# One whole-expert gate/up weight load per half, with the eight-way column reordering of x1 and its staging buffer

A Trainium2 kernel in raw Bass, reviewed for correctness before it was run.

## The reference

~~~python
import math
import jax, jax.numpy as jnp
from jax import lax
import numpy as np
D_MODEL = 1024
BATCH = 1
SEQ = 256
DEPTH = 1
HEAD_DIM = 64
N_DIFF_HEADS = D_MODEL // HEAD_DIM // 2
DIFF_QK_DIM = HEAD_DIM // 2
N_DIL_HEADS = D_MODEL // HEAD_DIM // 2
N_HEADS_TOTAL = N_DIFF_HEADS + N_DIL_HEADS
MIX_WIDTH = N_HEADS_TOTAL * HEAD_DIM
DIL_PATTERNS = ((128, 1), (512, 4), (2048, 16))
Q_BLOCK = 128
N_EXPERTS = 32
TOP_K = 4
D_FF = D_MODEL
SWIGLU_LIMIT = 7.0
SWIGLU_ALPHA = 1.702
MOE_BLOCK = 256
NORM_EPS = 1e-5
DIFF_Q_COLS = N_DIFF_HEADS * 2 * DIFF_QK_DIM
DIFF_K_COLS = N_DIFF_HEADS * 2 * DIFF_QK_DIM
DIFF_V_COLS = N_DIFF_HEADS * HEAD_DIM
DIL_Q_COLS = N_DIL_HEADS * HEAD_DIM
DIL_K_COLS = N_DIL_HEADS * HEAD_DIM
DIL_V_COLS = N_DIL_HEADS * HEAD_DIM
IN_COLS = DIFF_Q_COLS + DIFF_K_COLS + DIFF_V_COLS + DIL_Q_COLS + DIL_K_COLS + DIL_V_COLS
kernel_name = "hybrid_diffattn_dilated_moe_block"
def rms_norm(x, w):
    xf = x.astype(jnp.float32)
    y = xf * lax.rsqrt(jnp.mean(xf * xf, axis=-1, keepdims=True) + NORM_EPS)
    return (y * w.astype(jnp.float32)).astype(x.dtype)
def alibi_slopes(n):
    return jnp.exp2(-8.0 * jnp.arange(1, n + 1, dtype=jnp.float32) / n)
def diff_attention(q, k, v, slopes, lam):
    S = q.shape[1]
    scale = DIFF_QK_DIM ** -0.5
    outs = []
    for i in range(S // Q_BLOCK):
        q0 = i * Q_BLOCK
        kend = q0 + Q_BLOCK
        qb, kb, vb = q[:, q0:kend], k[:, :kend], v[:, :kend]
        s = jnp.einsum('bqhmd,bkhmd->bhmqk', qb, kb,
                       preferred_element_type=jnp.float32) * scale
        dist = (q0 + jnp.arange(Q_BLOCK))[:, None] - jnp.arange(kend)[None, :]
        s = s - slopes[None, :, None, None, None] * dist.astype(jnp.float32)
        s = jnp.where(dist >= 0, s, -jnp.inf)
        p = jax.nn.softmax(s, axis=-1)
        pd = p[:, :, 0] - lam * p[:, :, 1]
        outs.append(jnp.einsum('bhqk,bkhd->bqhd', pd.astype(v.dtype), vb))
    return jnp.concatenate(outs, axis=1)
def dilated_pattern(q, k, v, slopes, window, dilation):
    B, S, H, Dh = q.shape
    L = S // dilation
    W = window // dilation
    nb = -(-L // W)
    Lp = nb * W
    N = B * dilation
    def to_sub(t):
        t = t.reshape(B, L, dilation, H, Dh).transpose(0, 2, 1, 3, 4).reshape(N, L, H, Dh)
        return jnp.pad(t, ((0, 0), (0, Lp - L), (0, 0), (0, 0)))
    qs, ks, vs = to_sub(q), to_sub(k), to_sub(v)
    qb = qs.reshape(N, nb, W, H, Dh)
    def kv_blocks(t):
        prev = jnp.pad(t, ((0, 0), (W, 0), (0, 0), (0, 0)))[:, :Lp].reshape(N, nb, W, H, Dh)
        cur = t.reshape(N, nb, W, H, Dh)
        return jnp.concatenate([prev, cur], axis=2)
    kb, vb = kv_blocks(ks), kv_blocks(vs)
    s = jnp.einsum('nbqhd,nbkhd->nbhqk', qb, kb,
                   preferred_element_type=jnp.float32) * (Dh ** -0.5)
    dist = jnp.arange(W)[:, None] - jnp.arange(2 * W)[None, :] + W
    kpos = (jnp.arange(nb) * W - W)[:, None] + jnp.arange(2 * W)[None, :]
    valid = ((dist >= 0) & (dist <= W))[None, :, :] & (kpos >= 0)[:, None, :]
    s = s - slopes[None, None, :, None, None] * (dist * dilation).astype(jnp.float32)
    s = jnp.where(valid[None, :, None, :, :], s, -jnp.inf)
    lse = jax.nn.logsumexp(s, axis=-1)
    p = jnp.exp(s - lse[..., None])
    o = jnp.einsum('nbhqk,nbkhd->nbqhd', p.astype(v.dtype), vb)
    o = o.reshape(N, Lp, H, Dh)[:, :L]
    o = o.reshape(B, dilation, L, H, Dh).transpose(0, 2, 1, 3, 4).reshape(B, S, H, Dh)
    lse = lse.transpose(0, 1, 3, 2).reshape(N, Lp, H)[:, :L]
    lse = lse.reshape(B, dilation, L, H).transpose(0, 2, 1, 3).reshape(B, S, H)
    return o, lse
def dilated_attention(q, k, v, slopes):
    outs, lses = [], []
    for window, dilation in DIL_PATTERNS:
        o, l = dilated_pattern(q, k, v, slopes, window, dilation)
        outs.append(o)
        lses.append(l)
    wts = jax.nn.softmax(jnp.stack(lses, axis=0), axis=0)
    o = jnp.sum(wts[..., None] * jnp.stack(outs, axis=0).astype(jnp.float32), axis=0)
    return o.astype(q.dtype)
def moe_ffn(h, router_w, router_b, w_gate_up, b_gate_up, w_down, b_down):
    Bb, S, D = h.shape
    T = Bb * S
    xf = h.reshape(T, D)
    logits = (xf @ router_w + router_b).astype(jnp.float32)
    top_v, top_i = lax.top_k(logits, TOP_K)
    gates = jax.nn.softmax(top_v, axis=-1)
    flat_e = top_i.reshape(-1)
    flat_t = jnp.arange(T * TOP_K, dtype=jnp.int32) // TOP_K
    flat_g = gates.reshape(-1)
    order = jnp.argsort(flat_e)
    se = flat_e[order]
    counts = jnp.bincount(flat_e, length=N_EXPERTS)
    starts = jnp.cumsum(counts) - counts
    pcounts = (counts + MOE_BLOCK - 1) // MOE_BLOCK * MOE_BLOCK
    pends = jnp.cumsum(pcounts)
    pstarts = pends - pcounts
    dest = pstarts[se] + jnp.arange(T * TOP_K) - starts[se]
    n_blocks = -(-(T * TOP_K + N_EXPERTS * (MOE_BLOCK - 1)) // MOE_BLOCK)
    R = n_blocks * MOE_BLOCK
    row_tok = jnp.full((R,), T, dtype=jnp.int32).at[dest].set(flat_t[order])
    row_gate = jnp.zeros((R,), dtype=h.dtype).at[dest].set(flat_g[order].astype(h.dtype))
    block_e = jnp.minimum(jnp.searchsorted(pends, jnp.arange(n_blocks) * MOE_BLOCK, side='right'),
                          N_EXPERTS - 1)
    x_pad = jnp.concatenate([xf, jnp.zeros((1, D), xf.dtype)], axis=0)
    def expert_block(args):
        tok, g, e = args
        xb = x_pad[tok]
        gu = xb @ w_gate_up[e] + b_gate_up[e]
        gate, up = gu[:, :D_FF], gu[:, D_FF:]
        gate = jnp.minimum(gate, SWIGLU_LIMIT)
        up = jnp.clip(up, -SWIGLU_LIMIT, SWIGLU_LIMIT)
        act = (up + 1.0) * (gate * jax.nn.sigmoid(SWIGLU_ALPHA * gate))
        return (act @ w_down[e] + b_down[e]) * g[:, None]
    out_rows = lax.map(expert_block, (row_tok.reshape(n_blocks, MOE_BLOCK),
                                      row_gate.reshape(n_blocks, MOE_BLOCK), block_e))
    y = jax.ops.segment_sum(out_rows.reshape(R, D), row_tok, num_segments=T + 1)[:T]
    return y.reshape(Bb, S, D)
def setup_inputs(seed: int = 0) -> dict:
    key = jax.random.key(seed)
    ks = jax.random.split(key, 18)
    f32 = jnp.float32
    nrm = lambda k, shape, scale: jax.random.normal(k, shape, f32) * scale
    return {
        "x": nrm(ks[0], (BATCH, SEQ, D_MODEL), 1.0),
        "attn_norm_w": 1.0 + nrm(ks[1], (DEPTH, D_MODEL), 0.02),
        "w_in": nrm(ks[2], (DEPTH, D_MODEL, IN_COLS), D_MODEL ** -0.5),
        "diff_lambda_q1": nrm(ks[3], (DEPTH, DIFF_QK_DIM), 0.1),
        "diff_lambda_k1": nrm(ks[4], (DEPTH, DIFF_QK_DIM), 0.1),
        "diff_lambda_q2": nrm(ks[5], (DEPTH, DIFF_QK_DIM), 0.1),
        "diff_lambda_k2": nrm(ks[6], (DEPTH, DIFF_QK_DIM), 0.1),
        "diff_subln_w": 1.0 + nrm(ks[7], (DEPTH, HEAD_DIM), 0.02),
        "w_out": nrm(ks[8], (DEPTH, MIX_WIDTH, D_MODEL), MIX_WIDTH ** -0.5),
        "ffn_norm_w": 1.0 + nrm(ks[9], (DEPTH, D_MODEL), 0.02),
        "router_w": nrm(ks[10], (DEPTH, D_MODEL, N_EXPERTS), D_MODEL ** -0.5),
        "router_b": nrm(ks[11], (DEPTH, N_EXPERTS), 0.01),
        "w_gate_up": nrm(ks[12], (DEPTH, N_EXPERTS, D_MODEL, 2 * D_FF), D_MODEL ** -0.5),
        "b_gate_up": nrm(ks[13], (DEPTH, N_EXPERTS, 2 * D_FF), 0.01),
        "w_down": nrm(ks[14], (DEPTH, N_EXPERTS, D_FF, D_MODEL), D_FF ** -0.5),
        "b_down": nrm(ks[15], (DEPTH, N_EXPERTS, D_MODEL), 0.01),
        "final_norm_w": 1.0 + nrm(ks[16], (D_MODEL,), 0.02),
    }
def reference(x, attn_norm_w, w_in, diff_lambda_q1, diff_lambda_k1, diff_lambda_q2,
              diff_lambda_k2, diff_subln_w, w_out, ffn_norm_w, router_w, router_b,
              w_gate_up, b_gate_up, w_down, b_down, final_norm_w):
    B, S, _ = x.shape
    slopes = alibi_slopes(N_HEADS_TOTAL)
    diff_slopes = slopes[0::2]
    dil_slopes = slopes[1::2]
    split_at = list(np.cumsum([DIFF_Q_COLS, DIFF_K_COLS, DIFF_V_COLS,
                               DIL_Q_COLS, DIL_K_COLS])[:])
    for l in range(DEPTH):
        h = rms_norm(x, attn_norm_w[l])
        proj = h @ w_in[l]
        dq, dk, dv, lq, lk, lv = jnp.split(proj, split_at, axis=-1)
        dq = dq.reshape(B, S, N_DIFF_HEADS, 2, DIFF_QK_DIM)
        dk = dk.reshape(B, S, N_DIFF_HEADS, 2, DIFF_QK_DIM)
        dv = dv.reshape(B, S, N_DIFF_HEADS, HEAD_DIM)
        lam_init = 0.8 - 0.6 * math.exp(-0.3 * l)
        lam = (jnp.exp(jnp.sum(diff_lambda_q1[l] * diff_lambda_k1[l]).astype(jnp.float32))
               - jnp.exp(jnp.sum(diff_lambda_q2[l] * diff_lambda_k2[l]).astype(jnp.float32))
               + lam_init)
        o_diff = diff_attention(dq, dk, dv, diff_slopes, lam)
        o_diff = rms_norm(o_diff, diff_subln_w[l]) * (1.0 - lam_init)
        lq = lq.reshape(B, S, N_DIL_HEADS, HEAD_DIM)
        lk = lk.reshape(B, S, N_DIL_HEADS, HEAD_DIM)
        lv = lv.reshape(B, S, N_DIL_HEADS, HEAD_DIM)
        o_dil = dilated_attention(lq, lk, lv, dil_slopes)
        mix = jnp.concatenate([o_diff.reshape(B, S, DIFF_V_COLS),
                               o_dil.reshape(B, S, DIL_V_COLS)], axis=-1)
        x = x + mix @ w_out[l]
        x = x + moe_ffn(rms_norm(x, ffn_norm_w[l]), router_w[l], router_b[l],
                        w_gate_up[l], b_gate_up[l], w_down[l], b_down[l])
    return rms_norm(x, final_norm_w)
_drawn_inputs = setup_inputs
def setup_inputs(seed=0):
    import zlib
    import numpy as np
    out = dict(_drawn_inputs(seed))
    spreads = {}
    factors = {'b_gate_up': 8.0, 'b_down': 8.0, 'final_norm_w': 2.858}
    for name, (base, spread) in spreads.items():
        noise = np.random.default_rng([zlib.crc32(name.encode()), seed]).standard_normal(out[name].shape)
        drawn = base * np.exp(spread * noise) if base else spread * noise
        out[name] = __import__('jax').numpy.asarray(drawn.astype(out[name].dtype))
    for name, factor in factors.items():
        out[name] = (out[name] * factor).astype(out[name].dtype)
    return out
~~~

## The kernel before

This version passed the check below.

Parts that the change does not touch are left out, as marked.

~~~python
import numpy as np
import concourse.bass as bass
from concourse import mybir
from concourse.alu_op_type import AluOpType as ALU
from contextlib import ExitStack
F32 = mybir.dt.float32
I32 = mybir.dt.int32
U32 = mybir.dt.uint32
BF16 = mybir.dt.bfloat16
ACT = mybir.ActivationFunctionType
AX = mybir.AxisListType
P = 128
T, D = 256, 1024
TT = T // P
KT = D // P
HD = 64
NH = 8
DK = HD // 2
EPS = 1e-5
LAM_INIT = 0.8 - 0.6
NE, TOPK, FF = 32, 4, 1024
LIMIT, ALPHA = 7.0, 1.702
CAP = 64
PAIRS = NE // 2
ROUNDS = T // CAP
SLOPES = [2.0 ** (-8.0 * (i + 1) / (2 * NH)) for i in range(2 * NH)]
FAR = 1e30
WS = 2048
GUN, DNN = 8, 2
FIRST = 3
SCRATCH = 256
EXTRA = 3
def moe_block(nc, x, attn_norm_w, w_in, lq1, lk1, lq2, lk2, subln_w, w_out, ffn_norm_w, router_w, router_b,
              w_gate_up, b_gate_up, w_down, b_down, final_norm_w, out):
    ctx = ExitStack()
    with ctx:
        def sb(name, shape, dt=F32):
            return ctx.enter_context(nc.sbuf_tensor(name, shape, dt))
        def sem(name):
            return ctx.enter_context(nc.semaphore(name))
        gu_ring = sb("gu_ring", [P, 2 * GUN, WS])
        dn_ring = sb("dn_ring", [P, 2 * DNN, WS])
        xres = sb("xres", [P, TT, D])
        mixed = sb("mixed", [P, 2 * WS + 2048 + 7424])
        hmix = mixed[:, 2 * WS:2 * WS + 2048].rearrange("p (a d) -> p a d", a=TT)
        shared = mixed[:, 2 * WS + 2048:2 * WS + 2048 + 7424]
        dn_odd = mixed[:, 0:4 * WS].rearrange("p (s c) -> p s c", s=4)
        dn_whole = [dn_ring[:, :, :], dn_odd]
        dn_slot = [dn_ring[:, 0:2, :], dn_ring[:, 2:4, :], dn_odd[:, 0:2, :], dn_odd[:, 2:4, :]]
        posm = sb("posm", [P, TT, 2 + NE * ROUNDS + 2])
        gates = sb("gates", [P, TT, NE + 1])
        ident = sb("ident", [P, P])
        iota = sb("iota", [P, CAP])
        prm = sb("prm", [P, 17])
        rb = sb("rb", [P, NE])
        ffn_p = sb("ffn_p", [P, KT])
        ffn_4 = prm[:, 0:KT]
        st = sb("st", [P, 64])
        more_rounds = sb("more_rounds", [P, 1], I32)
        hT = gu_ring[:, 12, :].rearrange("p (k t) -> p k t", k=KT)
        qkT = gu_ring[:, 13:15, :].rearrange("p s (m t) -> p (s m) t", t=T)
        vS = gu_ring[:, 15, :].rearrange("p (a c) -> p a c", a=TT)
        NB = 2 * FF + D
        dn_flat = dn_ring[:, :, :].rearrange("p s c -> p (s c)")
        bias_rows, bias_rest = dn_flat[:, 0:NB], dn_flat[:, 2 * WS:2 * WS + NB]
        def part(a, n):
            return shared[:, a:a + n]
        mixT = part(0, 2048).rearrange("p (k t) -> p k t", k=KT)
        x1T = [part(3584, 1024).rearrange("p (k t) -> p k t", k=KT)] * TT
# ... lines 70 to 89 left out
        logits = part(2624, TT * NE).rearrange("p (a e) -> p a e", a=TT)
        slot0 = part(2688, TT * NE).rearrange("p (a e) -> p a e", a=TT)
        logitsT = part(3072, T)
        iota_1 = part(2848, CAP)
        iota_e = part(2752, NE)
        top_v = part(2784, 16).rearrange("p (a k) -> p a k", a=TT)
        top_i = part(2800, 16).bitcast(U32).rearrange("p (a k) -> p a k", a=TT)
        top_f = part(2816, 16).rearrange("p (a k) -> p a k", a=TT)
        top_e = part(2832, 16).rearrange("p (a k) -> p a k", a=TT)
        xg = part(3584, 1024).rearrange("p (k n) -> p k n", k=KT)
        up_t = act_t = part(2560, 512)
        sig_t = actT = part(2048, 512)
        combT = part(3328, 256)
        yrow = part(4608, 512)
        sel = part(5248, 256).rearrange("p (a e n) -> p a e n", a=TT, e=2)
        selg = part(5504, 256).rearrange("p (a e n) -> p a e n", a=TT, e=2)
        bias_sel = [part(5760 + CAP // 2 * i, CAP // 2).bitcast(BF16) for i in range(2)]
        expert_of = part(5824, NE + 1)
        psum = ctx.enter_context(nc.psum_tensor("psum", [P, 8, 512], F32))
        bank = [psum[:, i, :] for i in range(8)]
        x_in = [sem(f"x_in{i}") for i in range(TT)]
        prm_in = sem("prm_in")
        small_in = sem("small_in")
        bias_in = sem("bias_in")
        rw_in = sem("rw_in")
        ffn_in = sem("ffn_in")
        w_in_first = [sem(f"w_in_first{i}") for i in range(2)]
        w_in_in = [sem(f"w_in_in{i}") for i in range(12)]
        w_out_in = [sem(f"w_out_in{i}") for i in range(4)]
        gu_in = [sem(f"gu_in{i}") for i in range(GUN)]
        gu_wide = [sem(f"gu_wide{i}") for i in range(4)]
        dn_wide = [sem(f"dn_wide{i}") for i in range(2)]
        x1_copied = sem("x1_copied")
        x1_turned = sem("x1_turned")
        dn_in = [sem(f"dn_in{i}") for i in range(4)]
        fw_in = sem("fw_in")
        gu_tail = [sem(f"gu_tail{i}") for i in range(5)]
        dn_tail = [sem(f"dn_tail{i}") for i in range(5)]
        gate_done = sem("gate_done")
        out_done = sem("out_done")
        pool_step = sem("pool_step")
        tables = sem("tables")
        tri_made = sem("tri_made")
# ... lines 133 to 207 left out
        TURN_AT = {4: 0, 6: 1, 8: 2, 10: 3}
        PAIR_AT = {11: 4, 13: 5, 15: 6}
        DQK, DV = range(2)
        EQ, EK, EV = range(3)
        HALVES = [(c, h, k) for c in (EQ, EK, EV) for h in range(2) for k in range(KT)]
        FILLED = (0, 0, 8, 14, 20, 26, 32, 36, 42, 48)
        OUT = {9: [(0, 1), (0, 0)], 10: [(1, 0)], 11: [(2, 0)], 12: [(3, 0)], 13: [(1, 1)], 14: [(4, 0)], 15: [(5, 0)]}
        block = ctx.enter_context(nc.Block())
        @block.sync
        def _(sp):
            xv = x.rearrange(tok, p=P)
            for a in range(TT):
                sp.dma_start(xres[:, a, :], xv[:, a, :]).then_inc(x_in[a], 16)
            w_in_v = w_in.rearrange("o (k p) c -> p (o k) c", p=P)
            for k in range(2):
                sp.dma_start(gu_ring[:, 0, D * k:D * (k + 1)], w_in_v[:, k, 0:D]).then_inc(w_in_first[k], 16)
            for g in range(3):
                if g == 1:
                    for q in range(3):
                        rows = bias_rows[NE * q:NE * (q + 1), :]
                        sp.dma_start(rows[:, 0:2 * FF], b_gate_up[0, :, :]).then_inc(bias_in, 16)
                        sp.dma_start(rows[:, 2 * FF:NB], b_down[0, :, :]).then_inc(bias_in, 16)
                    for i, v in enumerate((lq1, lk1, lq2, lk2)):
                        sp.dma_start(lam_rows[:, i, :], v.broadcast_to([P, DK])).then_inc(small_in, 16)
                    sp.dma_start(rb[:, :], router_b.broadcast_to([P, NE])).then_inc(small_in, 16)
                for q in range(g == 0, 4):
                    s = 4 * g + q
                    sp.dma_start(gu_ring[:, s, :].rearrange("p (k c) -> p k c", k=2),
                                 w_in_v[:, 2 * q:2 * q + 2, D * g:D * (g + 1)]).then_inc(w_in_in[s], 16)
            w_out_v = w_out.rearrange("o (k p) c -> p (o k) c", p=P)
            gu_v = w_gate_up[0, :, :, :].rearrange("e (q p j) c -> p e q (j c)", p=P, j=2)
            gu_v4 = w_gate_up[0, :, :, :].rearrange("e (q p j) c -> p e q (j c)", p=P, j=4)
            dn_v = w_down[0, :, :, :].rearrange("e (p q k) c -> p e q (k c)", p=P, k=4)
            dn_v8 = w_down[0, :, :, :].rearrange("e (p k) c -> p e (k c)", p=P)
            def load_gu(e, half, q):
                s = 4 * half + q
                w = gu_v[:, e, q, :] if e < 4 else gu_v4[:, e, q // 2, 2 * WS * (q % 2):2 * WS * (q % 2 + 1)]
                sp.dma_start(gu_ring[:, 2 * s:2 * s + 2, :].rearrange("p j c -> p (j c)"), w).then_inc(gu_in[s], 16)
            def load_wide(e, half, q):
                r = GUN * half + 4 * q
                sp.dma_start(gu_ring[:, r:r + 4, :].rearrange("p (e j) c -> p e (j c)", e=1),
                             gu_v4[:, bass.ds(e, 1), q, :]).then_inc(gu_wide[2 * half + q], 16)
            def load_dn(e, half, q):
                slot = 2 * half + q
                sp.dma_start(dn_slot[slot].rearrange("p (e j) c -> p e (j c)", e=1),
                             dn_v[:, bass.ds(e, 1), q, :]).then_inc(dn_in[slot], 16)
            for s in range(GUN):
                if s == 2:
                    load_dn(1, 1, 0)
                    sp.wait_ge(bias_split, 1)
                    for q in range(4):
                        sp.dma_start(dn_ring[:, q, :].rearrange("p (k c) -> p k c", k=2),
                                     w_out_v[:, 2 * q:2 * q + 2, :]).then_inc(w_out_in[q], 16)
                if s < 6:
                    sp.wait_ge((dqk_used, eq_used, ev_used)[s // 2], 2 * (s % 2) + 2)
                elif s == 6:
                    sp.wait_ge(ev_used, 4)
                    sp.wait_ge(scores_done, NH)
                else:
                    sp.wait_ge(scores_done, 2 * NH)
                    sp.wait_ge(pv_done, NH)
# ... lines 269 to 272 left out
            sp.wait_ge(w_out_used, 9)
            sp.dma_start(dn_ring[:, 2, :], dn_v[:, 0, 1, 0:WS]).then_inc(dn_in[1], 16)
            sp.wait_ge(x1_done, 2 * TT)
            sp.dma_start(dn_ring[:, 3, :], dn_v[:, 0, 1, WS:2 * WS]).then_inc(dn_in[1], 16)
            sp.wait_ge(sq_done, 1 + TT)
            load_dn(1, 1, 1)
            def gu(e, chunks=range(4)):
                for q in chunks:
                    sp.wait_ge(gu_used, GUN * (e // 2 - 1) + (4 * (e % 2) + q + 1) + EXTRA)
                    load_gu(e, e % 2, q)
            def dn(e):
                for q in range(DNN):
                    sp.wait_ge(dn_used, 2 * (e - 2) + q + 1)
                    load_dn(e, e % 2, q)
            def gu_part(e, k, value):
                sp.wait_ge(gu_used, value)
                sp.dma_start(gu_ring[:, k, :], gu_v[:, e, k // 2, WS * (k % 2):WS * (k % 2 + 1)]).then_inc(gu_in[k // 2], 16)
            for k in range(6):
                gu_part(2, k, k + 1)
            sp.wait_ge(gu_used, 7)
            load_gu(2, 0, 3)
            sp.wait_ge(rounds_ready, 1)
            more = sp.value_load(more_rounds[0:1, 0:1], min_val=0, max_val=ROUNDS - 1)
            gu(3)
            dn(2)
            dn(3)
            gu(4)
            dn(4)
            gu(5)
            dn(5)
            def load_gu_half(j, e, half):
                for q in range(2):
                    sp.wait_ge(gu_used, j * GUN + (4 * half + 2 * q + 2 - GUN + EXTRA))
                    load_wide(e + half, half, q)
            def load_dn_both(j, e, half):
                for q in range(DNN):
                    sp.wait_ge(dn_used, j * (2 * DNN) + (DNN * half + q + 1 - 2 * DNN))
                    load_dn(e + half, half, q)
            def load_dn_wide(j, e, half):
                sp.wait_ge(dn_used, j * (2 * DNN) + (DNN * half - DNN))
                sp.dma_start(dn_whole[half].rearrange("p (e s) c -> p e (s c)", e=1),
                             dn_v8[:, bass.ds(e + half, 1), :]).then_inc(dn_wide[half], 16)
            with sp.Fori(0, more * PAIRS + (PAIRS - FIRST - 2)) as i:
                j = i + FIRST
                e = (j % PAIRS) * 2
                for half in range(2):
                    load_gu_half(j, e, half)
                    load_dn_wide(j, e, half)
            def load_gu_late(j, e, half, chunks=range(4)):
                for q in chunks:
                    sp.wait_ge(gu_used, j * GUN + (4 * half + q + 1 - GUN + EXTRA))
                    load_gu(e + half, half, q)
            j = more * PAIRS + (PAIRS - 2)
            for half in range(2):
                load_gu_late(j, NE - 4, half)
                load_dn_both(j, NE - 4, half)
            j = more * PAIRS + (PAIRS - 1)
            load_gu_late(j, NE - 2, 0)
            load_dn_both(j, NE - 2, 0)
            load_gu_late(j, NE - 2, 1, range(2))
            last4 = gu_v4[:, NE - 1, 1, :].rearrange("p (j c) -> p j c", j=4)
            sp.wait_ge(gu_used, j * GUN - 1 + EXTRA)
            sp.dma_start(gu_ring[:, 12, :], last4[:, 0, :]).then_inc(gu_tail[0], 16)
            sp.dma_start(gu_ring[:, 13, :], last4[:, 1, :]).then_inc(gu_tail[1], 16)
            sp.wait_ge(gu_used, j * GUN + EXTRA)
            sp.dma_start(gu_ring[:, 14, :], last4[:, 2, :]).then_inc(gu_tail[2], 16)
            sp.dma_start(gu_ring[:, 15, 0:FF], last4[:, 3, 0:FF]).then_inc(gu_tail[3], 16)
            sp.dma_start(gu_ring[:, 15, FF:WS], last4[:, 3, FF:WS]).then_inc(gu_tail[4], 16)
            sp.wait_ge(dn_used, j * (2 * DNN))
            sp.dma_start(dn_odd[:, 0, :], dn_v[:, NE - 1, 0, 0:WS]).then_inc(dn_tail[0], 16)
            sp.dma_start(dn_odd[:, 1, :], dn_v[:, NE - 1, 0, WS:2 * WS]).then_inc(dn_tail[1], 16)
            sp.dma_start(dn_odd[:, 2, :], dn_v[:, NE - 1, 1, 0:WS]).then_inc(dn_tail[2], 16)
            sp.dma_start(dn_odd[:, 3, 0:D], dn_v[:, NE - 1, 1, WS:WS + D]).then_inc(dn_tail[3], 16)
            sp.dma_start(dn_odd[:, 3, D:WS], dn_v[:, NE - 1, 1, WS + D:2 * WS]).then_inc(dn_tail[4], 16)
            sp.wait_ge(gu_used, j * GUN + EXTRA + 1)
            sp.dma_start(gu_ring[:, 0, 0:D], final_norm_w.rearrange("(a d) -> a d", a=1).broadcast_to([P, D]))\
                .then_inc(fw_in, 16)
            out_v = out.rearrange(tok, p=P)
# ... lines 351 to 403 left out
        def _(act):
            act.dma_start(prm_rows[0:8, :], attn_norm_w.rearrange("o (k p) -> (o k) p", p=P)).then_inc(prm_in, 16)
            act.dma_start(prm_rows[8:16, :], ffn_norm_w.rearrange("o (k p) -> (o k) p", p=P)).then_inc(prm_in, 16)
            def squares(a):
                return nc.scalar.activation(hmix[:, a, :], xres[:, a, :], ACT.Square, accum_out=st[:, a:a + 1])
# ... lines 409 to 411 left out
            for b, turned in ((0, KT + 2), (2, KT + 6)):
# ... lines 413 to 418 left out
                for k in (2 * b, 2 * b + 1):
                    nc.scalar.activation(hT[:, k, :], bank[4 + b][:, T * (k % 2):T * (k % 2 + 1)], ACT.Copy,
                                         scale=prm[:, k:k + 1]).then_inc(hT_ready_a, 1)
            act.wait_ge(lam_sum, 1)
            nc.scalar.activation(st[:, 6:8], st[:, 4:6], ACT.Exp).then_inc(lam_exp, 1)
            for i in range(2):
                act.dma_start(prm[HD * i:HD * (i + 1), 16:17], subln_w.rearrange("o d -> d o")).then_inc(sub_in, 16)
            def keep_v(done, n, b0, c0):
                act.wait_ge(done, n)
# ... lines 428 to 443 left out
            def turn_probs(g):
# ... lines 445 to 447 left out
                elif g >= 1:
                    act.wait_ge(pv_done, min(g, NH))
                nc.scalar.activation(probsT[g % 2 if g >= NH else 0], bank[6][:, 0:384], ACT.Copy).then_inc(probsT_ready, 1)
            def keep_pv(g):
                act.wait_ge(pv_done, g + 1)
                nc.scalar.activation(hmix[:, :, HD * g:HD * (g + 1)],
                                     bank[7][:, 0:P].rearrange("p (a d) -> p a d", a=TT), ACT.Copy).then_inc(pv_read, 1)
            def keep_mixT(kt):
                act.wait_ge(mixT_done, kt + 1)
# ... lines 457 to 462 left out
            for g in range(2 * NH + 1):
# ... lines 464 to 477 left out
                if g == NH:
                    act.wait_ge(scores_read, NH)
                    act.dma_start(rw, router_w.rearrange("o (k p) e -> p (o k) e", p=P)).then_inc(rw_in, 16)
                    act.dma_start(ffn_p[:, :].rearrange("p (q j) -> p q j", j=2),
                                  ffn_norm_w.rearrange("o (q p j) -> p (o q) j", p=P, j=2)).then_inc(ffn_in, 16)
            keep_mixT(NH - 1)
            for a in range(TT):
                if a == 1:
                    act.wait_ge(x1T_done, KT + 4)
                    nc.scalar.activation(x1T[1][:, 0:4, :].rearrange("p k t -> p (k t)"), bank[6][:, :], ACT.Copy)\
                        .then_inc(x1T_ready_a, 1)
                act.wait_ge(x1_ready, 2 * a + 2)
                squares(a).then_inc(sq_done, 1)
                if a == 0:
                    act.wait_ge(x1T_done, 4)
                    nc.scalar.activation(x1T[0][:, 0:4, :].rearrange("p k t -> p (k t)"), bank[4][:, :], ACT.Copy)\
                        .then_inc(x1T_ready_a, 1)
                act.wait_ge(top_ready, a + 1)
# ... lines 496 to 501 left out
            def keep_actT(n):
                act.wait_ge(actT_done, n)
                nc.scalar.activation(actT, bank[7][:, :], ACT.Copy).then_inc(actT_ready, 1)
            def keep_y(n):
                act.wait_ge(dn_used, n)
                nc.scalar.activation(yrow, bank[4][:, :], ACT.Copy).then_inc(yrow_ready, 1)
            def keep_comb(n, b=7):
                act.wait_ge(selT_done, n)
                nc.scalar.activation(combT, bank[b][:, 0:T], ACT.Copy).then_inc(combT_ready, 1)
            def expert(j, half, last=False):
                def nth(m, c):
                    return j * (2 * m) + (m * half + c)
                if last:
                    act.wait_ge(gate_done, 1)
                else:
                    act.wait_ge(gu_used, nth(4, 4) + EXTRA)
                nc.scalar.activation(sig_t, bank[2][:, :], ACT.Sigmoid, scale=ALPHA).then_inc(sig_ready, 1)
                keep_actT(nth(1, 1))
                if last:
                    keep_comb(nth(1, 1), 2)
                    keep_y(nth(DNN, DNN))
                else:
                    keep_y(nth(DNN, DNN))
                    keep_comb(nth(1, 1))
            act.wait_ge(gu_used, 4 + EXTRA)
            nc.scalar.activation(sig_t, bank[2][:, :], ACT.Sigmoid, scale=ALPHA).then_inc(sig_ready, 1)
            keep_actT(1)
            act.dma_start(ffn_4.rearrange("p (q j) -> p q j", j=4),
                          ffn_norm_w.rearrange("o (q p j) -> p (o q) j", p=P, j=4)).then_inc(ffn_in, 16)
            act.wait_ge(gu_used, 8 + EXTRA)
            nc.scalar.activation(yrow, bank[5][:, :], ACT.Sigmoid, scale=ALPHA).then_inc(sig_ready, 1)
            act.wait_ge(act_ready, 2)
            keep_y(DNN)
            keep_comb(1)
            keep_actT(2)
            keep_y(2 * DNN)
            keep_comb(2)
            act.wait_ge(combT_ready, 2)
            for i in range(2 * TT):
                if i:
                    act.wait_ge(x1_turned, i)
                nc.scalar.activation(bank[7][:, :], xres[:, i // 2, 512 * (i % 2):512 * (i % 2 + 1)], ACT.Copy)\
                    .then_inc(x1_copied, 1)
            with act.Fori(0, more * PAIRS + (PAIRS - 2)) as i:
                expert(i + 1, 0)
                expert(i + 1, 1)
            expert(more * PAIRS + (PAIRS - 1), 0)
            expert(more * PAIRS + (PAIRS - 1), 1, last=True)
            for a in range(TT):
                act.wait_ge(acc_done, a + 1)
                b = (0, 5)[a]
                nc.scalar.activation(hmix[:, a, :].rearrange("p (c n) -> p c n", c=2), psum[:, b:b + 2, :], ACT.Square,
                                     accum_out=st[:, a:a + 1]).then_inc(sq_done, 1)
            out_v = out.rearrange(tok, p=P)
            for a in range(TT):
# ... lines 557 to 559 left out
        def _(pe):
# ... lines 561 to 567 left out
            def turn_x(a, k):
                c = T * (k % 2) + P * a
                turn(bank[4 + k // 2][:, c:c + P], xres[:, a, P * k:P * (k + 1)]).then_inc(hT_done, 1)
            def project(chunk, k):
                s = 4 * chunk + k // 2
                base = D * (k % 2)
                w = gu_ring[:, s, base:base + D]
                if s == 0:
                    pe.wait_ge(w_in_first[k], 16)
                elif k % 2 == 0:
                    pe.wait_ge(w_in_in[s], 16)
                if chunk == DQK:
                    for m in range(KT):
                        b, c = m // 2, T * (m % 2)
                        last = mm(bank[b][:, c:c + T], w[:, P * m:P * (m + 1)], hT[:, k, :],
                                  start=(k == 0 and m % 2 == 0), stop=(k == KT - 1), skip_group_check=True)
                    if k % 2:
                        last.then_inc(dqk_used, 1)
# ... lines 586 to 741 left out
            def turn_x1(a, k):
                pe.wait_ge(x1_ready, 2 * a + 1 + k // 4)
                b, c = ((4 + k // 4, P * (k % 4)) if a == 0 else (6, P * k) if k < 4 else (7, P * (k - 4)) if k < 6
                        else (5, P * (k - 6)))
                turn(bank[b][:, c:c + P], xres[:, a, P * k:P * (k + 1)]).then_inc(x1T_done, 1)
            def router_logits(a):
                for k in range(KT):
# ... lines 749 to 847 left out
            def times_gate_up(k, b, half, b0):
                w = gu_ring[:, 8 * half + k, FF * b:FF * (b + 1)]
                for c in range(2):
                    last = mm(bank[b0 + b][CAP * c:CAP * (c + 1), :], xg[:, k, CAP * half:CAP * (half + 1)],
# ... lines 852 to 854 left out
            def first_gate_up(ks):
                for k in ks:
# ... lines 857 to 861 left out
                    if k != 6:
                        last.then_inc(gu_used, 1)
            def parts_more(s):
                return 16 * (s < 3)
            def gate_up(j, half, tail=False, ks=range(KT), b0=2, wide=True, late=0):
                for k in ks:
                    s = 4 * half + k // 2
                    if tail and 4 <= k < 7:
                        pe.wait_ge(gu_tail[k - 4], 16)
                    elif tail and k % 2 == 0:
                        pe.wait_ge(gu_in[s], 16 * (FIRST + 2))
                    elif late and k % 2 == 0:
                        pe.wait_ge(gu_in[s], 16 * (FIRST + late) + parts_more(s))
                    elif late:
                        pass
                    elif wide and k % 4 == 0:
                        pe.wait_ge(gu_wide[2 * half + k // 4], j * 16 - 16 * (FIRST - 1))
                    elif not wide and k % 2 == 0:
                        pe.wait_ge(gu_in[s], j * 16 + 16 + parts_more(s))
                    for b in range(2):
                        if tail and k == 7:
                            pe.wait_ge(gu_tail[3 + b], 16)
                        last = times_gate_up(k, b, half, b0)
                        if tail and k == 7 and b == 0:
                            last.then_inc(gate_done, 1)
                    if k % 2:
                        last.then_inc(gu_used, 1)
            def down_wide(j, half):
                pe.wait_ge(dn_wide[half], j * 16 - 16 * (FIRST - 1))
                for k in range(KT):
                    a0 = P * (k % 4) + CAP * (k // 4)
# ... lines 893 to 897 left out
                    if k % 4 == 3:
                        last.then_inc(dn_used, 1)
            def nth_down(n, half):
                return [(2 * half + q, 16 * (n + (half == 0 and q == 1))) for q in range(DNN)]
            def down(j, half, loaded, tail=False):
                for k in range(KT):
                    q = k // 4
                    slot, value = loaded[q]
                    if tail:
                        if k in (0, 2, 4, 6, 7):
                            pe.wait_ge(dn_tail[{0: 0, 2: 1, 4: 2, 6: 3, 7: 4}[k]], 16)
                    elif k % 4 == 0:
                        pe.wait_ge(dn_in[slot], value)
                    a0 = P * (k % 4) + CAP * (k // 4)
# ... lines 912 to 916 left out
                    if k % 4 == 3:
                        last.then_inc(dn_used, 1)
            def down_bias(half):
                for c in range(2):
# ... lines 921 to 927 left out
            def expert(j, half, loaded, last_one=False, turned=True):
# ... lines 929 to 933 left out
                if half == 0:
                    gate_up_bias(nth(1, 2), 1)
                elif last_one:
                    turn_sel(nth(1, 1), 2)
                else:
                    gather(j + 2, turned)
                pe.wait_ge(actT_ready, nth(1, 1))
# ... lines 941 to 943 left out
                if loaded is None:
                    down_wide(j, half)
                else:
                    down(j, half, loaded)
                turn_sel(nth(1, 1))
# ... lines 949 to 959 left out
            gate_up_bias(2, 1, b0=5)
            gate_up(0, 1, ks=range(4), b0=5, wide=False)
            turn_act(1)
            gate_up(0, 1, ks=range(4, KT), b0=5, wide=False)
            down_bias(0)
            pe.wait_ge(actT_ready, 1)
            down(0, 0, nth_down(1, 0))
            turn_sel(1)
            pe.wait_ge(act_ready, 2)
            begin_sum(1, 1)
            begin_sum(1, 0)
            expert(0, 1, nth_down(1, 1), turned=False)
            gate_up(1, 0, wide=False)
            pe.wait_ge(x1_turned, 2 * TT)
            for j in range(1, FIRST):
                expert(j, 0, nth_down(j + 1, 0))
                gate_up(j, 1, wide=False)
                expert(j, 1, nth_down(j + 1, 1))
                gate_up(j + 1, 0, wide=(j + 1 == FIRST))
            more = pe.value_load(more_rounds[0:1, 0:1], min_val=0, max_val=ROUNDS - 1)
            with pe.Fori(0, more * PAIRS + (PAIRS - FIRST - 3)) as i:
                j = i + FIRST
                expert(j, 0, None)
                gate_up(j, 1)
                expert(j, 1, None)
                gate_up(j + 1, 0)
# ... lines 986 to 990 left out
            j = more * PAIRS + (PAIRS - 2)
            expert(j, 0, nth_down(FIRST + 1, 0))
            gate_up(j, 1, late=1)
            expert(j, 1, nth_down(FIRST + 1, 1))
            gate_up(j + 1, 0, late=2)
            j = more * PAIRS + (PAIRS - 1)
            expert(j, 0, nth_down(FIRST + 2, 0))
            gate_up(j, 1, tail=True)
            expert(j, 1, nth_down(FIRST + 2, 1), last_one=True)
            for last in combine(more * (2 * PAIRS) + 2 * PAIRS):
                last.then_inc(acc_done, 1)
        @block.vector
        def _(dve):
            V = nc.vector
# ... lines 1005 to 1017 left out
            dve.wait_ge(prmT_done, 1)
            V.tensor_copy(prm[:, 0:16], bank[0][:, 0:16]).then_inc(prm_ready, 1)
            dve.wait_ge(prm_ready, 1)
            for b, turned in ((1, KT + 4), (3, KT + 8)):
# ... lines 1022 to 1123 left out
            for g in range(2 * NH):
# ... lines 1125 to 1136 left out
                if g == 2:
                    dve.wait_ge(sub_in, 16 * 2)
                    V.tensor_scalar(prm[:, 16:17], prm[:, 16:17], 1.0 - LAM_INIT, None, ALU.mult).then_inc(sub_ready, 1)
                if g in (2, 3, 4, 6):
                    h = (2, 3, 4, 6).index(g)
# ... lines 1142 to 1148 left out
            dve.wait_ge(rw_in, 16)
            V.tensor_tensor(rw, rw, prm[:, 8:16].unsqueeze(2).broadcast_to([P, KT, NE]), ALU.mult).then_inc(rw_ready, 1)
            link(V.tensor_copy(iota_e, iota[:, 0:NE]))
            link(V.tensor_scalar(iota_1, iota[:, :], 1.0, None, ALU.add))
# ... lines 1153 to 1155 left out
            def choose_bias(e, half):
                V.tensor_copy(bias_sel[half][0:3 * NE, :],
                              expert_of[0:3 * NE, bass.ds(e, 1)].broadcast_to([3 * NE, CAP])).then_inc(bias_sel_ready, 1)
            choose_bias(0, 0)
            def add_x1(a):
# ... lines 1161 to 1221 left out
            wide2 = [P, TT, TOPK, NE]
            dve.wait_ge(ffn_in, 16)
            dve.wait_ge(top_exp, 2)
            link(V.reciprocal(st[:, 52:54], st[:, 48:50]))
# ... lines 1226 to 1228 left out
            first_xg(0)
            first_xg(1)
            link(V.tensor_reduce(gates[:, :, 0:NE], selg_k.rearrange("p a k e -> p a e k"), AX.X, ALU.add))
            link(V.tensor_copy(gates[:, :, NE:NE + 1], gates[:, :, 0:1]))
            four = [P, TT, 2, CAP]
            def one_hot(dst, c, n):
                return V.tensor_tensor(dst, posm[:, :, bass.ds(c, n)].unsqueeze(3).broadcast_to(four),
                                       iota[:, :].unsqueeze(1).unsqueeze(1).broadcast_to(four), ALU.is_equal)
            def choose(pos_c, gate_c, chain):
                chain(one_hot(selg, pos_c, 1))
                V.tensor_tensor(selg, selg, gates[:, :, bass.ds(gate_c, 1)].unsqueeze(3).broadcast_to(four),
                                ALU.mult).then_inc(selg_ready, 1)
            def keep_xg(v, w=ffn_4):
                for b in range(2):
                    dve.wait_ge(gather_done, v * 2 + (b + 1))
                    V.tensor_tensor(xg[:, 4 * b:4 * b + 4, :], bank[2 + b][:, :].rearrange("p (k n) -> p k n", k=4),
                                    w[:, 4 * b:4 * b + 4].unsqueeze(2).broadcast_to([P, 4, P]), ALU.mult)\
                        .then_inc(xg_ready, 1)
            for r in range(ROUNDS):
                link(V.tensor_scalar(posm[:, :, 2 + NE * r:2 + NE * (r + 1)], slot0, 1.0 + CAP * r, None, ALU.subtract))
            for i in range(2, 4):
                first_xg(i)
            dve.wait_ge(counts_done, 1)
            link(V.reduce_max(st[:, 54:55], bank[5][:, 0:NE], AX.X))
            link(V.tensor_scalar(st[:, 55:56], st[:, 54:55], float(CAP), 1.0, ALU.is_gt, ALU.add))
# ... lines 1254 to 1261 left out
            STEPS = 7
# ... lines 1263 to 1275 left out
            def expert(j, half, chain, last=False, last_pair=False):
# ... lines 1277 to 1279 left out
                if not last:
                    dve.wait_ge(bias_used, nth(1, 1))
                    choose_bias(i * 2 + (half + 1), 1 - half)
                if half == 0 and not last_pair:
                    next_sel(j, chain)
                dve.wait_ge(gu_used, nth(4, 4) + EXTRA)
                activate(nth(1, 1), chain)
                if last:
                    return
                if half == 1:
                    keep_xg(j + 2)
                dve.wait_ge(selT_done, nth(1, 1))
                choose(j * 2 + (half + 3), i * 2 + (half + 1), chain)
# ... lines 1293 to 1301 left out
            next_sel(0, link)
            dve.wait_ge(gu_used, 4 + EXTRA)
            activate(1, link)
            dve.wait_ge(gu_used, 8 + EXTRA)
            activate(2, link, 5, yrow)
            dve.wait_ge(selT_done, 1)
            choose(3, 1, link)
            dve.wait_ge(bias_used, 2)
            choose_bias(2, 0)
            keep_xg(2, ffn_p)
            dve.wait_ge(selT_done, 2)
            choose(4, 2, link)
            for i in range(2 * TT):
                dve.wait_ge(x1_copied, i + 1)
                V.tensor_copy(xres[:, i // 2, 512 * (i % 2):512 * (i % 2 + 1)].rearrange("t (j p) -> t j p", j=4),
                              bank[7][:, :].rearrange("t (p j) -> t j p", j=4)).then_inc(x1_turned, 1)
            dve.wait_ge(ffn_in, 16 * 2)
            with dve.Fori(0, more * PAIRS + (PAIRS - 2)) as i:
                pair(i + 1)
            pair(more * PAIRS + (PAIRS - 1), True)
            def last_mean(a):
                dve.wait_ge(sq_done, 4 + a)
                V.tensor_scalar(st[:, a:a + 1], st[:, a:a + 1], 1.0 / D, EPS, ALU.mult, ALU.add).then_inc(ms_ready, 1)
            def last_norm(a, c):
                dve.wait_ge(rs_ready, 4 + NH // 2 + a)
                V.scalar_tensor_tensor(out=hmix[:, a, 512 * c:512 * (c + 1)], in0=bank[(0, 5)[a] + c][:, :],
                                       scalar=st[:, 2 + a:3 + a], in1=gu_ring[:, 0, 512 * c:512 * (c + 1)],
                                       op0=ALU.mult, op1=ALU.mult).then_inc(h_ready, 1)
            dve.wait_ge(fw_in, 16)
# ... lines 1331 to 1336 left out
_INS = ['x', 'attn_norm_w', 'w_in', 'diff_lambda_q1', 'diff_lambda_k1', 'diff_lambda_q2', 'diff_lambda_k2',
        'diff_subln_w', 'w_out', 'ffn_norm_w', 'router_w', 'router_b', 'w_gate_up', 'b_gate_up', 'w_down', 'b_down',
        'final_norm_w']
def kernel(**inputs):
# ... lines 1341 to 1344 left out
    for name in _INS:
        a = np.ascontiguousarray(inputs[name])
        arrays[f"in_{name}_dram"] = a
        args.append(nc.dram_tensor(f"in_{name}_dram", a.shape, mybir.dt.from_np(a.dtype), kind="ExternalInput").ap())
    out = nc.dram_tensor("out_0_dram", (1, T, D), F32, kind="ExternalOutput").ap()
# ... lines 1350 to 1353 left out
~~~

## The change

In the steady loop each half's gate/up weights now arrive in one DMA of eight consecutive rows per partition, `gu_v8`, instead of two DMAs of four rows. This gives larger contiguous runs and fewer waits. The contraction index of chunk `k` becomes d = 8p + k, so the FFN norm weights are reloaded in that order as `ffn_8` and x1 is permuted across all 1024 columns at once. A 1024-column row does not fit PSUM bank 7, so the permutation is staged in SBUF as `x1_stage`, over the activation scratch that is idle between expert pairs.

~~~diff
--- before.py
+++ after.py
@@ -53,9 +53,9 @@
         iota = sb("iota", [P, CAP])
         prm = sb("prm", [P, 17])
         rb = sb("rb", [P, NE])
         ffn_p = sb("ffn_p", [P, KT])
-        ffn_4 = prm[:, 0:KT]
+        ffn_8 = prm[:, 0:KT]
         st = sb("st", [P, 64])
         more_rounds = sb("more_rounds", [P, 1], I32)
         hT = gu_ring[:, 12, :].rearrange("p (k t) -> p k t", k=KT)
         qkT = gu_ring[:, 13:15, :].rearrange("p s (m t) -> p (s m) t", t=T)
@@ -98,8 +98,9 @@
         top_e = part(2832, 16).rearrange("p (a k) -> p a k", a=TT)
         xg = part(3584, 1024).rearrange("p (k n) -> p k n", k=KT)
         up_t = act_t = part(2560, 512)
         sig_t = actT = part(2048, 512)
+        x1_stage = part(2048, D)
         combT = part(3328, 256)
         yrow = part(4608, 512)
         sel = part(5248, 256).rearrange("p (a e n) -> p a e n", a=TT, e=2)
         selg = part(5504, 256).rearrange("p (a e n) -> p a e n", a=TT, e=2)
@@ -116,9 +117,9 @@
         w_in_first = [sem(f"w_in_first{i}") for i in range(2)]
         w_in_in = [sem(f"w_in_in{i}") for i in range(12)]
         w_out_in = [sem(f"w_out_in{i}") for i in range(4)]
         gu_in = [sem(f"gu_in{i}") for i in range(GUN)]
-        gu_wide = [sem(f"gu_wide{i}") for i in range(4)]
+        gu_wide = [sem(f"gu_wide{i}") for i in range(2)]
         dn_wide = [sem(f"dn_wide{i}") for i in range(2)]
         x1_copied = sem("x1_copied")
         x1_turned = sem("x1_turned")
         dn_in = [sem(f"dn_in{i}") for i in range(4)]
@@ -235,19 +236,18 @@
                     sp.dma_start(gu_ring[:, s, :].rearrange("p (k c) -> p k c", k=2),
                                  w_in_v[:, 2 * q:2 * q + 2, D * g:D * (g + 1)]).then_inc(w_in_in[s], 16)
             w_out_v = w_out.rearrange("o (k p) c -> p (o k) c", p=P)
             gu_v = w_gate_up[0, :, :, :].rearrange("e (q p j) c -> p e q (j c)", p=P, j=2)
-            gu_v4 = w_gate_up[0, :, :, :].rearrange("e (q p j) c -> p e q (j c)", p=P, j=4)
+            gu_v8 = w_gate_up[0, :, :, :].rearrange("e (p j) c -> p e (j c)", p=P)
             dn_v = w_down[0, :, :, :].rearrange("e (p q k) c -> p e q (k c)", p=P, k=4)
             dn_v8 = w_down[0, :, :, :].rearrange("e (p k) c -> p e (k c)", p=P)
             def load_gu(e, half, q):
                 s = 4 * half + q
-                w = gu_v[:, e, q, :] if e < 4 else gu_v4[:, e, q // 2, 2 * WS * (q % 2):2 * WS * (q % 2 + 1)]
+                w = gu_v[:, e, q, :] if e < 4 else gu_v8[:, e, 2 * WS * q:2 * WS * (q + 1)]
                 sp.dma_start(gu_ring[:, 2 * s:2 * s + 2, :].rearrange("p j c -> p (j c)"), w).then_inc(gu_in[s], 16)
-            def load_wide(e, half, q):
-                r = GUN * half + 4 * q
-                sp.dma_start(gu_ring[:, r:r + 4, :].rearrange("p (e j) c -> p e (j c)", e=1),
-                             gu_v4[:, bass.ds(e, 1), q, :]).then_inc(gu_wide[2 * half + q], 16)
+            def load_wide(e, half):
+                sp.dma_start(gu_ring[:, GUN * half:GUN * (half + 1), :].rearrange("p (e j) c -> p e (j c)", e=1),
+                             gu_v8[:, bass.ds(e, 1), :]).then_inc(gu_wide[half], 16)
             def load_dn(e, half, q):
                 slot = 2 * half + q
                 sp.dma_start(dn_slot[slot].rearrange("p (e j) c -> p e (j c)", e=1),
                              dn_v[:, bass.ds(e, 1), q, :]).then_inc(dn_in[slot], 16)
@@ -300,11 +300,10 @@
             dn(4)
             gu(5)
             dn(5)
             def load_gu_half(j, e, half):
-                for q in range(2):
-                    sp.wait_ge(gu_used, j * GUN + (4 * half + 2 * q + 2 - GUN + EXTRA))
-                    load_wide(e + half, half, q)
+                sp.wait_ge(gu_used, j * GUN + (4 * half + 4 - GUN + EXTRA))
+                load_wide(e + half, half)
             def load_dn_both(j, e, half):
                 for q in range(DNN):
                     sp.wait_ge(dn_used, j * (2 * DNN) + (DNN * half + q + 1 - 2 * DNN))
                     load_dn(e + half, half, q)
@@ -329,9 +328,9 @@
             j = more * PAIRS + (PAIRS - 1)
             load_gu_late(j, NE - 2, 0)
             load_dn_both(j, NE - 2, 0)
             load_gu_late(j, NE - 2, 1, range(2))
-            last4 = gu_v4[:, NE - 1, 1, :].rearrange("p (j c) -> p j c", j=4)
+            last4 = gu_v8[:, NE - 1, 4 * WS:8 * WS].rearrange("p (j c) -> p j c", j=4)
             sp.wait_ge(gu_used, j * GUN - 1 + EXTRA)
             sp.dma_start(gu_ring[:, 12, :], last4[:, 0, :]).then_inc(gu_tail[0], 16)
             sp.dma_start(gu_ring[:, 13, :], last4[:, 1, :]).then_inc(gu_tail[1], 16)
             sp.wait_ge(gu_used, j * GUN + EXTRA)
@@ -525,10 +524,10 @@
                     keep_comb(nth(1, 1))
             act.wait_ge(gu_used, 4 + EXTRA)
             nc.scalar.activation(sig_t, bank[2][:, :], ACT.Sigmoid, scale=ALPHA).then_inc(sig_ready, 1)
             keep_actT(1)
-            act.dma_start(ffn_4.rearrange("p (q j) -> p q j", j=4),
-                          ffn_norm_w.rearrange("o (q p j) -> p (o q) j", p=P, j=4)).then_inc(ffn_in, 16)
+            act.dma_start(ffn_8.rearrange("p (o j) -> p o j", o=1),
+                          ffn_norm_w.rearrange("o (p j) -> p o j", p=P)).then_inc(ffn_in, 16)
             act.wait_ge(gu_used, 8 + EXTRA)
             nc.scalar.activation(yrow, bank[5][:, :], ACT.Sigmoid, scale=ALPHA).then_inc(sig_ready, 1)
             act.wait_ge(act_ready, 2)
             keep_y(DNN)
@@ -536,13 +535,13 @@
             keep_actT(2)
             keep_y(2 * DNN)
             keep_comb(2)
             act.wait_ge(combT_ready, 2)
-            for i in range(2 * TT):
-                if i:
-                    act.wait_ge(x1_turned, i)
-                nc.scalar.activation(bank[7][:, :], xres[:, i // 2, 512 * (i % 2):512 * (i % 2 + 1)], ACT.Copy)\
-                    .then_inc(x1_copied, 1)
+            act.wait_ge(dn_used, 2 * DNN)
+            for a in range(TT):
+                if a:
+                    act.wait_ge(x1_turned, a)
+                nc.scalar.activation(x1_stage, xres[:, a, :], ACT.Copy).then_inc(x1_copied, 1)
             with act.Fori(0, more * PAIRS + (PAIRS - 2)) as i:
                 expert(i + 1, 0)
                 expert(i + 1, 1)
             expert(more * PAIRS + (PAIRS - 1), 0)
@@ -873,10 +872,10 @@
                     elif late and k % 2 == 0:
                         pe.wait_ge(gu_in[s], 16 * (FIRST + late) + parts_more(s))
                     elif late:
                         pass
-                    elif wide and k % 4 == 0:
-                        pe.wait_ge(gu_wide[2 * half + k // 4], j * 16 - 16 * (FIRST - 1))
+                    elif wide and k == 0:
+                        pe.wait_ge(gu_wide[half], j * 16 - 16 * (FIRST - 1))
                     elif not wide and k % 2 == 0:
                         pe.wait_ge(gu_in[s], j * 16 + 16 + parts_more(s))
                     for b in range(2):
                         if tail and k == 7:
@@ -969,9 +968,9 @@
             begin_sum(1, 1)
             begin_sum(1, 0)
             expert(0, 1, nth_down(1, 1), turned=False)
             gate_up(1, 0, wide=False)
-            pe.wait_ge(x1_turned, 2 * TT)
+            pe.wait_ge(x1_turned, TT)
             for j in range(1, FIRST):
                 expert(j, 0, nth_down(j + 1, 0))
                 gate_up(j, 1, wide=False)
                 expert(j, 1, nth_down(j + 1, 1))
@@ -1237,9 +1236,9 @@
             def choose(pos_c, gate_c, chain):
                 chain(one_hot(selg, pos_c, 1))
                 V.tensor_tensor(selg, selg, gates[:, :, bass.ds(gate_c, 1)].unsqueeze(3).broadcast_to(four),
                                 ALU.mult).then_inc(selg_ready, 1)
-            def keep_xg(v, w=ffn_4):
+            def keep_xg(v, w=ffn_8):
                 for b in range(2):
                     dve.wait_ge(gather_done, v * 2 + (b + 1))
                     V.tensor_tensor(xg[:, 4 * b:4 * b + 4, :], bank[2 + b][:, :].rearrange("p (k n) -> p k n", k=4),
                                     w[:, 4 * b:4 * b + 4].unsqueeze(2).broadcast_to([P, 4, P]), ALU.mult)\
@@ -1310,12 +1309,12 @@
             choose_bias(2, 0)
             keep_xg(2, ffn_p)
             dve.wait_ge(selT_done, 2)
             choose(4, 2, link)
-            for i in range(2 * TT):
-                dve.wait_ge(x1_copied, i + 1)
-                V.tensor_copy(xres[:, i // 2, 512 * (i % 2):512 * (i % 2 + 1)].rearrange("t (j p) -> t j p", j=4),
-                              bank[7][:, :].rearrange("t (p j) -> t j p", j=4)).then_inc(x1_turned, 1)
+            for a in range(TT):
+                dve.wait_ge(x1_copied, a + 1)
+                V.tensor_copy(xres[:, a, :].rearrange("t (j p) -> t j p", j=KT),
+                              x1_stage.rearrange("t (p j) -> t j p", j=KT)).then_inc(x1_turned, 1)
             dve.wait_ge(ffn_in, 16 * 2)
             with dve.Fori(0, more * PAIRS + (PAIRS - 2)) as i:
                 pair(i + 1)
             pair(more * PAIRS + (PAIRS - 1), True)
~~~

## The check

The check is the build for the chip, then a run in the instruction-level simulator with its race detector on. The run must end, and the outputs must be finite and agree with the reference within bounds. The ways it can end:

A. it passes
B. a data race: two accesses to the same memory (SBUF, PSUM or DRAM) that nothing orders, a PSUM bank conflict among them
C. a semaphore race: a wait that different increments can meet, or an increment or clear that is not ordered with a wait and can change what the wait sees
D. deadlock or hang: instructions wait on each other for ever, whether the build finds the cycle, the simulator stops, or the run times out
E. NaN or inf turns up in an output or on the way
F. wrong values: finite, but they differ from the reference by more than the check allows
G. a read of memory that was never written or still holds another tile's data, or an access out of bounds
H. the build refuses the kernel: no space, an operand or instruction that the hardware rules do not allow, or a check of the builder such as low-precision accumulation
I. the chip stops the program with an error

## The review, before the run

**Layout.** `gu_v8` puts row d = 8p + j at partition p, ring row j. The DVE copy `"t (p j) -> t j p"` with j=KT puts that column at 128j + p, and `ffn_8` uses `"o (p j) -> p o j"`. All three agree. `load_gu` for e ≥ 4 takes rows 2q and 2q+1, and `last4` takes rows 4 to 7. Pair 1 (experts 2 and 3) keeps `gu_v`, `turned=False` and `ffn_p`. Safe.

**Wide load counts.** `gu_wide[half]` gets 16 per trip. PE waits for `j * 16 - 16 * (FIRST - 1)`, which is 16 at j=3. SP waits for `gu_used` ≥ 8j + 4·half − 4 + 3, which is exactly the end of pair j−1's same half. All eight rows have therefore been read before they are overwritten. The next DMA on each semaphore follows PE's use of the previous one, so no two are in flight on it together. Late and tail loads still wait chunk by chunk.

**Deadlock.** SP issues gu(j,0), dn(j,0), gu(j,1), dn(j,1). Each needs only pair j−1's work, and PE does that work before it needs the load. No cycle.

**DMA size.** Each partition moves 8·2048·4 = 65,536 contiguous bytes, twice the earlier run. The Trainium skill's page "DMA: Bandwidth & Descriptors" names rows longer than 64 KiB as the awkward case; this is exactly 64 KiB. Small build risk.

**xres.** PE's `gather(2)` finishes before DVE turns anything, because `keep_xg(2, ffn_p)` waits for `gather_done` 6. ACT reads row a before DVE overwrites it, through `x1_copied`. PE's later gathers follow `pe.wait_ge(x1_turned, TT)`, and there are exactly two increments.

**Entry to x1_stage.** `part(2048, D)` covers columns 2048–3071, which is `sig_t`/`actT` (2048–2559) and `up_t`/`act_t` (2560–3071). Before the first copy, ACT has waited for `act_ready` 2, `actT_done` 2 and `dn_used` 4. Every reader and writer of expert 1's scratch is finished. The range starts just past the end of `dn_odd`, at shared column 2048. Safe.

**Between the two rows.** `act.wait_ge(x1_turned, a)` guards ACT's second copy against DVE's first read. Safe.

**Exit from x1_stage: least trust.** After its second copy (a=1) ACT enters the loop at `expert(1, 0)`. Its only wait before the sigmoid is `act.wait_ge(gu_used, nth(4, 4) + EXTRA)`, with value 8 + 4 + 3 = 15. The sigmoid then writes `sig_t`, columns 2048–2559 of the stage. DVE's second `V.tensor_copy` reads all of `x1_stage` and signals `x1_turned` = 2.

`gu_used` counts 7 for `first_gate_up`, 11 after `gate_up(0, 1)` and 15 after `gate_up(1, 0, wide=False)`. On PE that last call stands before `pe.wait_ge(x1_turned, TT)`. The 15th increment therefore carries no knowledge of the second turn.

Looking for another path: `gate_up(1, 0)` needs xg from `keep_xg(2)`, bias rows from `choose_bias(2, 0)`, and weights from SP loads that wait on `gu_used` ≤ 7. All the DVE work among these precedes the turn loop in DVE's order. ACT itself waits only for `x1_turned` ≥ 1. Nothing orders DVE's read of row a=1 before ACT's sigmoid write.

The old stage was bank 7. Its next writer was PE, behind the `x1_turned` wait, so that wait was enough; with an SBUF stage whose next writer is ACT, it is not.

In likely timing the two copies finish before the sixteen gate/up products per column half, so the values may well be right. A detector that follows semaphore order should still report the pair. An ACT wait for `x1_turned` ≥ TT after the copy loop would close it.

**Numerics.** Only the grouping of the contraction changes, still in fp32. Negligible.

Chances: A 13%, B 76%, C 2%, D 1%, E 1%, F 2%, G 1%, H 4%, I 0%.

Forecast: B.

## The result

The version failed with a data race.

~~~text
RaceCondition: Single-core race (core 0)
WRITE(mixed) without proper synchronization with prior op READ(mixed) which is DVE instruction #256, but this WRITE is only synchronized with DVE instructions through #255.
Prior Instruction I-3144 : DVE TensorCopy wait:S[x1_copied]>=2 out=[dt.float32@xres_set+1024:[[2048, 128], [1, 1024]]] in=[dt.float32@mixed_set+8192:[[13568, 128], [1, 8], [8, 128]]]  update:S[x1_turned]++1
Current Instruction I-637 : ACT Activation wait:S[gu_used]>=R[Activation_tmp_634] out=[dt.float32@mixed_set+8192:[[13568, 128], [1, 512]]] in=[dt.float32@psum_set+1024:[[4096, 128], [1, 512]], 0, 1.702, 0] func=ActivationFunctionType.Sigmoid  update:S[sig_ready]++1
~~~

## The repair

A later version passed the same check. Against the failing version:

~~~diff
--- before.py
+++ after.py
@@ -535,18 +535,19 @@
             keep_actT(2)
             keep_y(2 * DNN)
             keep_comb(2)
             act.wait_ge(combT_ready, 2)
             act.wait_ge(dn_used, 2 * DNN)
             for a in range(TT):
                 if a:
                     act.wait_ge(x1_turned, a)
                 nc.scalar.activation(x1_stage, xres[:, a, :], ACT.Copy).then_inc(x1_copied, 1)
+            act.wait_ge(x1_turned, TT)
             with act.Fori(0, more * PAIRS + (PAIRS - 2)) as i:
                 expert(i + 1, 0)
                 expert(i + 1, 1)
             expert(more * PAIRS + (PAIRS - 1), 0)
             expert(more * PAIRS + (PAIRS - 1), 1, last=True)
             for a in range(TT):
                 act.wait_ge(acc_done, a + 1)
                 b = (0, 5)[a]
                 nc.scalar.activation(hmix[:, a, :].rearrange("p (c n) -> p c n", c=2), psum[:, b:b + 2, :], ACT.Square,
@@ -1308,18 +1309,19 @@
             dve.wait_ge(bias_used, 2)
             choose_bias(2, 0)
             keep_xg(2, ffn_p)
             dve.wait_ge(selT_done, 2)
             choose(4, 2, link)
             for a in range(TT):
                 dve.wait_ge(x1_copied, a + 1)
                 V.tensor_copy(xres[:, a, :].rearrange("t (j p) -> t j p", j=KT),
                               x1_stage.rearrange("t (p j) -> t j p", j=KT)).then_inc(x1_turned, 1)
+            dve.wait_ge(x1_turned, TT)
             dve.wait_ge(ffn_in, 16 * 2)
             with dve.Fori(0, more * PAIRS + (PAIRS - 2)) as i:
                 pair(i + 1)
             pair(more * PAIRS + (PAIRS - 1), True)
             def last_mean(a):
                 dve.wait_ge(sq_done, 4 + a)
                 V.tensor_scalar(st[:, a:a + 1], st[:, a:a + 1], 1.0 / D, EPS, ALU.mult, ALU.add).then_inc(ms_ready, 1)
             def last_norm(a, c):
                 dve.wait_ge(rs_ready, 4 + NH // 2 + a)
~~~

## Which parts matter

Each of these was run through the same check:

- only the part of the repair at lines 544 to 544 (from `with act.Fori(0, more * PAIRS + (PAIRS - 2)) as i:`) of the failing version: passed the check
- only the part of the repair at lines 1317 to 1317 (from `dve.wait_ge(ffn_in, 16 * 2)`) of the failing version: failed with a data race, as before

## Why

**The fault.** The change moves the staging buffer of the x1 permutation from PSUM bank 7 to SBUF, but leaves the closing wait where it was, on PE, changing only its count. The new stage is `x1_stage = part(2048, D)`. It shares columns with `sig_t = actT = part(2048, 512)` and `up_t = act_t = part(2560, 512)`.

In the old version the next writer of the stage, bank 7, was PE. It stood behind `pe.wait_ge(x1_turned, 2 * TT)`, so that wait protected DVE's last read. With the stage in SBUF, the next writer of columns 2048–2559 is ACT's sigmoid, and ACT has no such wait.

**The order of events.**

- ACT's loop does `act.wait_ge(x1_turned, a)` only for a=1. It therefore knows that one turn is finished.
- ACT then issues the second copy, which raises `x1_copied` to 2, and enters `act.Fori`. At i=0 `expert(1, 0)` waits for `gu_used` ≥ `nth(4, 4) + EXTRA` = 8 + 4 + 3 = 15, then writes `sig_t`.
- DVE's second `V.tensor_copy` waits for `x1_copied` ≥ 2 and reads all 1024 columns.
- On PE, `gu_used` is 7 after `first_gate_up`, 11 after `gate_up(0, 1)` and 15 after `gate_up(1, 0, wide=False)`. That last call stands before `pe.wait_ge(x1_turned, TT)`, so the 15th increment says nothing of the second turn.

**The message.** `shared` starts at column 2·2048 + 2048 = 6144 of `mixed`, and 6144 + 2048 = 8192. That matches `mixed_set+8192` in both instructions.

The read goes to `xres_set+1024`, which is row a=1, and carries `x1_copied` ≥ 2, so it is the second turn. The write is 512 columns from `psum_set+1024`, which is bank 2, with scale 1.702: the sigmoid into `sig_t`. "Only synchronized with DVE instructions through #255" fits ACT's knowledge ending at the first turn, although the message does not name #255.

**The repair.** `act.wait_ge(x1_turned, TT)` before `act.Fori` removes the fault. `x1_turned` reaches 2 only when the second DVE copy has completed, and every later ACT write follows the wait in ACT's order. This is a real ordering, not a silenced report. It cannot wait in a circle with the turns, because both ACT copies precede it in code. The run with this line alone passed.

`dve.wait_ge(x1_turned, TT)` is not needed for this check. Alone, it failed with the same class of race. It holds back DVE's later work, while the `gu_used` increments that release the sigmoid come from PE work already placed before PE's own wait.

**Not settled.** The register in `S[gu_used]>=R[Activation_tmp_634]` has no printed value, so the message alone does not tell which half or trip it was. By the count above, the first sigmoid of the loop is the exposed one. Nor do the runs show whether the sigmoid would overtake the read on a chip, or whether any value would come out wrong there.

## On a chip

It could do harm on a chip: a sigmoid that wrote stage columns before DVE had read them would put activation values in place of part of x1 for row a=1 in `xres`, and later gathers would read them. The Trainium skill's page "Trainium Architecture — The Big Picture" says that engines run in parallel, ordered only by semaphores, and calls unsynced access to the same memory a real hazard. How often the timing would allow it is not shown.

## The review in hindsight

The forecast was right, in both the letter and the place. The deciding step was to ask, for the new stage, who writes those columns next and what that engine waits for: "Its only wait before the sigmoid is `act.wait_ge(gu_used, nth(4, 4) + EXTRA)`, with value 8 + 4 + 3 = 15." It then counted `gu_used` along PE's code and found the 15th increment before `pe.wait_ge(x1_turned, TT)`, so PE's own wait gave no path; it also traced that call's inputs back and found none behind the turns.

It also compared the old stage with the new one and saw that the protecting wait stood on the wrong engine for the new writer. The fix it proposed, an ACT wait for `x1_turned` ≥ TT after the copy loop, is the line that passed alone.

The remark that the copies probably finish before the gate/up products is a timing guess that no run shows; the argument that the pair is unordered did not rest on it. The small build risk it kept for the 64 KiB rows did not come true: the version with the ACT wait added built and passed with those DMAs unchanged.

## What to carry to other kernels

When a staging buffer moves to other memory, list again who writes that memory next, and on which engine. A wait that protected the old place may stand on an engine that never writes the new one. A loop of N handoffs that waits only for the previous one leaves the last read unconfirmed by that loop, so check what orders that read before the next writer; here it took a wait for the full count. To credit an indirect path, find where the increment that frees the writer is issued and check whether the protecting wait comes before it in that engine's code, or before something that engine has waited for.
